# A change to a kernel

A Trainium2 kernel in Tile. Each change is traced through the code before it is run; then its result is given, and at the end why.

## The inputs

From the reference program:

~~~python
D_MODEL = 1024
BATCH = 1
SEQ = 256
DEPTH = 2
DEC_BATCH = 8
DEC_SEQ = 8
PAST_LEN = 2048
PAGE_SIZE = 128
MIX = D_MODEL
G_A = MIX // 4
G_B = MIX // 4
G_C = MIX // 4
G_D = MIX // 4
N_MIXERS = 4
HEAD_DIM = 64
A_HEADS = G_A // HEAD_DIM
CHUNK = 128
POOL_WINDOWS = (2, 4, 8, 16)
POOL_GROUPS = len(POOL_WINDOWS)
POOL_GDIM = G_B // POOL_GROUPS
POOL_BUF = max(POOL_WINDOWS) - 1
SCONV_W = 3
DCONV_W = 31
D_FF = 128 * ((8 * D_MODEL // 3 + 127) // 128)
N_ADA = 9
ALPHA = (2 * DEPTH) ** 0.25
BETA = (8 * DEPTH) ** -0.25
SPLIT_SIZES = (G_A, G_A, G_B, G_C, G_C, G_C, G_D, G_D)
IN_COLS = sum(SPLIT_SIZES)
SPLIT_POINTS = tuple(int(s) for s in np.cumsum(SPLIT_SIZES)[:-1])
kernel_name = "hymba_style_conv_pool_sgu_decoder_step"
_first_inputs = setup_inputs
_narrow_inputs = setup_inputs
~~~

The reference program's inputs, by name, type and shape:

~~~text
x_prompt: float32 [1, 256, 1024]
x_sample: float32 [8, 8, 1024]
state_pool: float32 [2, 8, 15, 256]
state_sconv: float32 [2, 8, 2, 256]
state_dconv: float32 [2, 8, 30, 256]
c_prompt: float32 [1, 1024]
c_sample: float32 [8, 1024]
ln_in_g: float32 [1024]
ln_in_b: float32 [1024]
w_ada: float32 [2, 1024, 9216]
b_ada: float32 [2, 9216]
ffn1_w_gate: float32 [2, 1024, 2816]
ffn1_w_up: float32 [2, 1024, 2816]
ffn1_w_down: float32 [2, 2816, 1024]
w_in: float32 [2, 1024, 2048]
sgu_ln_g: float32 [2, 256]
sgu_ln_b: float32 [2, 256]
sgu_w: float32 [2, 4, 128, 128]
sgu_b: float32 [2, 4, 128]
pool_w: float32 [2, 4, 64, 64]
pool_scale: float32 [2, 256]
sconv_w: float32 [2, 3, 256]
dconv_w: float32 [2, 31, 256]
dconv_b: float32 [2, 256]
conv_ln_g: float32 [2, 256]
conv_ln_b: float32 [2, 256]
out_norm_g: float32 [2, 1024]
w_out: float32 [2, 1024, 1024]
ffn2_w_gate: float32 [2, 1024, 2816]
ffn2_w_up: float32 [2, 1024, 2816]
ffn2_w_down: float32 [2, 2816, 1024]
post_ln_g: float32 [2, 3, 1024]
post_ln_b: float32 [2, 3, 1024]
~~~

## The kernel

This version passes the check below. Parts that the changes do not touch are left out, as marked.

~~~python
import numpy as np
import concourse.bass as bass
import concourse.tile as tile
from concourse import mybir
F32 = mybir.dt.float32
F32R = mybir.dt.float32r
AF = mybir.ActivationFunctionType
ALU = mybir.AluOpType
PSUM = bass.MemoryType.PSUM
P = 128
DM = 1024
NK = DM // P
L = 2
DFF = 2816
NF = DFF // P
NP_ = 256
NB = 8
NT_S = 8
NS = NB * NT_S
N = NP_ + NS
ALPHA = float((2 * L) ** 0.25)
EPS = 1e-5
EPS_RMS = 1e-6
POOL_BUF = 15
WIN = (2, 4, 8, 16)
TOKB = ((0, 128), (128, 256), (192, 320))
UP = 44
DN = 22
U_FFN1 = 0
U_DN1 = UP
U_IN = UP + DN
U_OUT = U_IN + 16
U_FFN2 = U_OUT + 8
U_DN2 = U_FFN2 + UP
U_LAYER = U_DN2 + DN
RAW_BUFS = 6
SPLIT_BUFS = 6
LOOKAHEAD = 4
CH = 5
AHEAD = (2, 2, 4, 4, 7, 8, 10)
START = "aawaawaawaa"
FIRST = (4, 6, 7)
Z_PRE = (5, 6, 7, 7)
Z_POST = (5, 6, 6, 8)
ADA_LN = (4, 4, 4, 4, 4)
ADA_FFN = (12, 4, 8, 0)
ADA_IN = (8, 4)
ADA_OUT = (4, 4)
RUN = 2
LN_ADA = (3, 2, 3)
PRESUB = 3
WO_ORDER = (0, 1, 3, 2, 6, 5, 4, 7)
WO_GROUPS = (2, 1, 3, 0)
TAIL_SPLIT = (1, (0, 0, 0, 0, 2, 1, 0, 0))
MIX_SEQ = """
    pool0 hc0 xb1 up0 val vstat up1 gc0 gb0 vnorm cconv0 gc1 hc1 gb1 mean cconv1 sub sq4 ada6 ctaps0 ctaps1 cgate0
    cgate1 stat4 pow4 vgain ada2 sq2 bc4 norm swish stat2 sq3 sgu pow2 pool1 ada2 stat3 bc2 pow3 poolmm mul2 hi2
    sq1 sgate bc3 lo2 sq0 ada2 stat1 mul3 hi3 pow1 ko0 stat0 lo3 pow0 bc1 mul1 ko1 hi1 lo1 step step bc0 mul0 hi0
    ada18 ko2 lo0 ko3 ko4 ko5
""".split()
MIX_OPS = [(w.rstrip("0123456789"), int("0" + w.lstrip("abcdefghijklmnopqrstuvwxyz"))) for w in MIX_SEQ]
PE_UNIT, PE_ADA, DVE_SPLIT, DVE_TAP = 3.3, 0.99, 1.15, 0.465
DVE_COST = {"pool": 3.5, "vstat": 1.3, "vnorm": 0.1, "cconv": 0.5, "ctaps": 1.2, "cgate": 0.4, "vgain": 2.0, "sgate": 1.0,
            "mul": 0.9, "lo": 0.8, "sub": 0.8, "norm": 0.8}
def _pcols():
    cols, n = {}, 0
    def add(name, w):
        nonlocal n
        cols[name] = (n, n + w)
        n += w
    add("ln_in_g", 8)
    add("ln_in_b", 8)
    for l in range(L):
        for i in range(3):
            add(f"pg{l}{i}", 8)
            add(f"pb{l}{i}", 8)
    for l in range(L):
        add(f"b_ada{l}", 72)
        add(f"ong{l}", 8)
        add(f"psc{l}", 2)
        add(f"dcb{l}", 2)
        add(f"clg{l}", 2)
        add(f"clb{l}", 2)
        add(f"scw{l}", 6)
        add(f"dcw{l}", 62)
    return cols, n
PC, PN = _pcols()
PLN = PC["b_ada0"][0]
PCHALF = PC["b_ada1"][0]
def ada_parts():
    order = [(0, part, q, 2) for q in (0, 2, 4, 6) for part in (0, 1)]
    for l in range(L):
        for part in range(9):
            if l == 0 and part < 2:
                continue
            order.append((l, part, 0, 8))
    return order
ADA = ada_parts()
ADA_PIECES = []
for _i, _p in enumerate(ADA):
    _n = _p[3] // 2
    ADA_PIECES += [(_i, _j, _n) for _j in range(_n)]
def ada_schedule():
    at = {0: 8}
    def spread(lo, hi, n):
        runs = n // RUN
        assert n == runs * RUN
        for i in range(runs):
            u = lo + (i * (hi - lo)) // runs
            at[u] = at.get(u, 0) + RUN
    for l in range(L):
        b = l * U_LAYER
        for i, u in enumerate((0, U_IN, U_FFN2)):
            if l or i:
                at[b + u] = ADA_LN[3 * l + i - 1]
        spread(b + 8, b + 62, ADA_FFN[2 * l])
        spread(b + U_IN + 6, b + U_OUT, ADA_IN[l])
        at[b + U_OUT] = ADA_OUT[l]
        spread(b + U_FFN2 + 8, b + U_LAYER - 6, ADA_FFN[2 * l + 1])
    assert sum(at.values()) == len(ADA_PIECES), (sum(at.values()), len(ADA_PIECES))
    return at
def ahead(u):
    return AHEAD[u] if u < len(AHEAD) else u + LOOKAHEAD + 1
class Stream:
    def __init__(self, kk):
        self.kk = kk
        self.total = L * U_LAYER
        self.at = ada_schedule()
        items, nsplit, na = [], 0, 0
        for c in START:
            if c == "a":
                items.append(("a", na))
                na += 1
            else:
                items.append(("w", nsplit // 2))
                nsplit += 2
        for u in range(self.total):
            for _ in range(self.at.get(u, 0) if u else 0):
                items.append(("a", na))
                na += 1
            while nsplit < min(ahead(u), self.total):
                if nsplit % 2 == 0:
                    items.append(("w", nsplit // 2))
                nsplit += 1
        self.items = items
        self.index = {it: i for i, it in enumerate(items)}
        self.left = [2 if it[0] == "w" else 1 for it in items]
        self.tiles = {}
        self.issued = 0
        self.u = -1
        self.pos = 8
        self.nsplit = 0
        self.ada_next = 0
        self.budget = 0
        self.keep = 0
        self.hold = False
        self.defer = False
        self.cur = None
        self.units = {}
        self.abg = []
        self.hook = None
    def pump(self):
        kk = self.kk
        while self.issued < len(self.items):
            i = self.issued
            if i >= RAW_BUFS and self.left[i - RAW_BUFS] > 0:
                break
            kind, n = self.items[i]
            t = kk.raw.tile([P, 2048], F32, tag="raw", name=f"raw{i}")
            src = kk.io["w_main"][n] if kind == "w" else kk.io["w_ada"][n]
            kk.nc.sync.dma_start(t, src)
            self.tiles[i] = t
            self.issued += 1
    def get(self, it):
        return self.tiles[self.index[it]]
    def done(self, it):
        i = self.index[it]
        self.left[i] -= 1
        if self.left[i] == 0:
            del self.tiles[i]
        self.pump()
    def split_hi(self, n):
        kk, out = self.kk, []
        while self.nsplit < min(n, self.total):
            s = self.nsplit
            it = ("w", s // 2)
            if self.index[it] not in self.tiles:
                break
            raw = self.get(it)[:, (s % 2) * 1024:(s % 2) * 1024 + 1024]
            hi = kk.sp.tile([P, 1024], F32R, tag="whi", name=f"whi{s}")
            lo = kk.sp.tile([P, 1024], F32R, tag="wlo", name=f"wlo{s}")
            kk.nc.scalar.copy(hi, raw)
            self.units[s] = (hi, lo)
            out.append((it, raw, hi, lo))
            self.nsplit += 1
        return out
    def split_lo(self, todo):
        for it, raw, hi, lo in todo:
            self.kk.nc.vector.tensor_tensor(lo, raw, hi, op=ALU.subtract)
            self.done(it)
    def split_until(self, n):
        while self.nsplit < min(n, self.total):
            todo = self.split_hi(self.nsplit + 1)
            assert todo
            self.split_lo(todo)
    def open_budget(self, u=None):
        self.budget += 2 * self.at.pop(self.u + 1 if u is None else u, 0)
    def ada(self, n):
        for _ in range(min(n, self.budget)):
            self.kk.ada_mm(self.ada_next)
            self.ada_next += 1
            self.budget -= 1
    def next_unit(self):
        kk = self.kk
        if not self.defer:
            kk.ada_adv(3)
        self.open_budget()
        nada = max(self.budget - self.keep, 0)
        self.ada(nada)
        kk.ada_adv(1)
        self.u += 1
        todo = [] if self.hold else self.split_hi(ahead(self.u))
        if self.hook:
            self.hook(self.u % U_LAYER - U_IN, nada / 2)
        self.split_lo(todo)
        assert self.nsplit > self.u
        for _ in range(min(2, len(self.abg))):
            self.abg.pop(0)()
        self.cur = self.units.pop(self.u)
        self.pos = 0
    def flush_abg(self, n):
        for _ in range(min(n, len(self.abg))):
            self.abg.pop(0)()
    def tile(self, n=1):
        if self.pos == 8:
            self.next_unit()
        assert self.pos + n <= 8
        hi, lo = self.cur
        a, b = self.pos * P, (self.pos + n) * P
        self.pos += n
        return hi[:, a:b], lo[:, a:b]
def sam(ap):
    return ap.rearrange("p (b t) -> p b t", t=NT_S)
class Kern:
    def __init__(self, tc, io, pools):
        self.tc = tc
        self.nc = tc.nc
        self.io = io
        self.raw, self.sp, self.c, self.t, self.ps = pools
        self.pend = []
        self.ada_done = set()
        self.tight = False
        self.st = Stream(self)
    def T(self, name, dt=F32):
        return self.big.tile([P, N], dt, tag="h", name=name)
    def mm(self, name, w=N):
        return self.ps.tile([P, w], F32, tag="mm", bufs=6, name=name)
    def rn(self, name):
        return self.ps.tile([P, 332], F32, tag="rn", bufs=2, name=name)
    def pc(self, name):
        a, b = PC[name]
        return self.par[:, a:b]
    def cbc(self, ap, n):
        return ap.unsqueeze(2).to_broadcast(list(ap.shape) + [n])
    def setup(self):
        nc, io = self.nc, self.io
        c = self.c
        xt = [self.sp.tile([P, DM], F32, tag="wlo", name=f"xt{b}") for b in range(3)]
# ... lines 269 to 271 left out
        self.cs = c.tile([P, NK, 32], F32, name="cs")
        self.par = c.tile([P, PN], F32, name="par")
        self.ident = c.tile([P, P], F32, name="ident")
        self.sel = c.tile([P, 54], F32, name="sel")
        nc.scalar.dma_start(self.cs, io["cT"])
        nc.scalar.dma_start(self.par, io["par"])
        nc.scalar.dma_start(self.ident, io["ident"])
        nc.scalar.dma_start(self.sel, io["sel"])
        self.st.pump()
        nc.scalar.activation(self.cs, self.cs, AF.Silu)
        self.o1024 = c.tile([P, P], F32, name="o1024")
        nc.vector.memset(self.o1024, 1.0 / 1024)
        self.k1024 = self.o1024[:, 0:1]
        self.o256 = c.tile([P, P], F32, name="o256")
        nc.vector.memset(self.o256, 1.0 / 256)
        self.mhalf = c.tile([P, 3], F32, name="mhalf")
        nc.vector.memset(self.mhalf, -0.5)
        for l in range(L):
            a0 = PC[f"b_ada{l}"][0]
            v = self.par[:, a0:a0 + 72].rearrange("p (i s k) -> p i s k", s=3, k=8)[:, :, 1:3, :]
            nc.vector.tensor_scalar(v, v, 1.0, None, op0=ALU.add)
        self.ada_sb = [c.tile([P, 72, 9], F32, name=f"ada{l}") for l in range(L)]
        mv = c.tile([P, 3, 2], F32, name="mvx")
        rs = c.tile([P, 6], F32, name="rsx")
        nc.vector.memset(mv, 1.0)
        for b in range(3):
            n = P if b < 2 else NS
            bs = self.t.tile([P, 2, 6], F32, tag="bsx", bufs=2, name=f"bsx{b}")
            for h in range(2):
                nc.vector.bn_stats(bs[:n, h, :], xt[b][:n, h * 512:(h + 1) * 512])
            nc.vector.bn_aggr(mv[:n, b, :], bs[:n])
        nc.vector.tensor_scalar(rs[:, 0:3], mv[:, :, 1], EPS, None, op0=ALU.add)
        nc.gpsimd.tensor_tensor(rs[:, 3:6], rs[:, 0:3], self.mhalf, op=ALU.pow)
        for b in range(3):
            n = P if b < 2 else NS
            nc.vector.tensor_scalar(xt[b][:n], xt[b][:n], mv[:n, b, 0:1], rs[:n, 3 + b:4 + b],
                                    op0=ALU.subtract, op1=ALU.mult)
        st = self.st
        st.open_budget(0)
        st.keep = 999
        zs = []
        pts = {}
        def turn(k):
            pt = pts[k] = self.mm(f"xtp{k}", 332)
            for b in range(3):
                n = P if b < 2 else NS
                nc.tensor.transpose(pt[:, b * P:b * P + n], xt[b][:n, k * P:(k + 1) * P], self.ident[:n, :n])
        def land(k):
            z = c.tile([P, N], F32, tag="res", bufs=8, name=f"x{k}")
            if k % 2:
                nc.scalar.copy(z, pts.pop(k)[:, 0:N])
            else:
                nc.vector.tensor_copy(z, pts.pop(k)[:, 0:N])
            zs.append(z)
        st.ada(2)
        self.ada_adv(1)
        st.ada(2)
        turn(0)
        turn(1)
        todo = st.split_hi(1)
        self.ada_adv(2)
        land(0)
        land(1)
        self.ada_adv(3)
        for k in range(2, 6):
            turn(k)
        return zs, todo, turn, land
    def setup2(self):
        nc, c = self.nc, self.c
        self.apar = c.tile([P, PLN], F32, name="apar")
        nc.vector.tensor_scalar(self.apar, self.par[:, :PLN], ALPHA, None, op0=ALU.mult)
        pm = self.rn("bmean")
        nc.tensor.matmul(pm[:, 0:PLN], self.o1024, self.apar, start=True, stop=True)
        t = c.tile([P, PLN], F32, name="bm")
        nc.vector.tensor_copy(t, pm[:, 0:PLN])
        v = t.rearrange("p (g k) -> p g k", k=8)
        for h in (4, 2, 1):
            nc.vector.tensor_tensor(v[:, :, 0:h], v[:, :, 0:h], v[:, :, h:2 * h], op=ALU.add)
        w = self.apar.rearrange("p (g two k) -> p g two k", two=2, k=8)[:, :, 1, :]
        m = t.rearrange("p (g two k) -> p g two k", two=2, k=8)[:, :, 1, 0]
        nc.vector.tensor_tensor(w, w, self.cbc(m, 8), op=ALU.subtract)
    def layer_consts(self, l):
        nc, io, c = self.nc, self.io, self.c
        self.wsT = c.tile([P, 4, P], F32, tag="wsT", name=f"wsT{l}")
        nc.sync.dma_start(self.wsT, io["wsT"][:, l])
        self.wsS = c.tile([P, 4, 64], F32, tag="wsS", name=f"wsS{l}")
        nc.sync.dma_start(self.wsS, io["wsS"][:, l])
        self.pw = c.tile([P, 2, P], F32, tag="pw", name=f"pw{l}")
        nc.sync.dma_start(self.pw, io["pw"][:, l])
        self.sgln = c.tile([P, 2, 256], F32, tag="sgln", name=f"sgln{l}")
        nc.sync.dma_start(self.sgln, io["sgln"][:, l])
        self.sgb = c.tile([P, 2, P], F32, tag="sgb", name=f"sgb{l}")
        nc.sync.dma_start(self.sgb, io["sgb"][:, l])
        if l == 0:
            self.inv = c.tile([P, 2, 17], F32, name="inv")
            nc.sync.dma_start(self.inv, io["inv"])
        nc.gpsimd.affine_select(self.wsT, self.wsT, pattern=[[0, 4], [1, P]], compare_op=ALU.is_ge,
                                fill=0.0, base=0, channel_multiplier=-1)
        nc.gpsimd.affine_select(self.wsS, self.wsS, pattern=[[0, 4], [8, 8], [1, 8]], compare_op=ALU.is_ge,
                                fill=0.0, base=64, channel_multiplier=-1)
    def ada_mm(self, h):
        nc = self.nc
        n, h = h // 2, h % 2
        i, j, npc = ADA_PIECES[n]
        nm = ADA[i][3]
        kn = NK // npc
        wt = self.st.get(("a", n)).rearrange("p (k c) -> p k c", k=kn)
        if (j, h) == (0, 0):
            if self.tight:
                self.ada_adv(3)
            self.ada_ps = self.rn(f"adp{n}") if nm == 2 else self.mm(f"adp{n}", 328)
        ps = self.ada_ps
        if nm == 2:
            for q in (2 * h, 2 * h + 1):
                for g in range(4):
                    k = g // 2 * 4 + q
                    nc.tensor.matmul(ps[32 * g:32 * g + 32, 0:P], self.cs[:, k, :],
                                     wt[:, k, g % 2 * P:g % 2 * P + P], start=(q == 0), stop=(q == 3))
        else:
            w, k = nm * 32, kn * j + h
            for g in range(4):
                nc.tensor.matmul(ps[32 * g:32 * g + 32, 0:w], self.cs[:, k, :], wt[:, h, g * w:(g + 1) * w],
                                 start=(k == 0), stop=(k == NK - 1))
        if h:
            self.st.done(("a", n))
            if j == npc - 1:
                self.pend.append([i, ps, None, 0])
    def ada_adv(self, stage, frm=0):
        nc = self.nc
        for e in self.pend:
            n, ps, ev, s = e
            l, part, m0, nm = ADA[n]
            ng = 2 if nm == 2 else 4
            w, nj, ne = nm // ng * P, nm // ng, 9 * ng
            sel = self.sel[:, 0:36] if ng == 4 else self.sel[:, 36:54]
            if s < frm:
                continue
            if s < 1 <= stage:
                ev = self.t.tile([P, 256], F32, tag="adev", bufs=2, name=f"adev{n}")
                nc.scalar.copy(ev[:, 0:w], ps[:, 0:w])
                e[2], e[3] = ev, 1
            if e[3] < 2 <= stage:
                for j in range(nj):
                    nc.tensor.matmul(ps[:, 256 + ne * j:256 + ne * j + ne], ev[:, j * P:(j + 1) * P], sel,
                                     start=True, stop=True)
                e[3] = 2
            if e[3] < 3 <= stage:
                m = part * 8 + m0
                a0 = PC[f"b_ada{l}"][0] + m
                o = self.ada_sb[l][:, m:m + nm, :].rearrange("p (g j) e -> p j g e", j=nj)
                b = self.par[:, a0:a0 + nm].rearrange("p (g j) -> p j g", j=nj)
                s_ = ps[:, 256:256 + ne * nj].rearrange("p (j g e) -> p j g e", j=nj, e=9)
                nc.vector.tensor_tensor(o, s_, b.unsqueeze(3).to_broadcast([P, nj, ng, 9]), op=ALU.add)
                e[3] = 3
                self.ada_done.add((l, part, m0))
        self.pend = [e for e in self.pend if e[3] < 3]
    def ada_step(self):
        for st in (3, 2, 1):
            self.ada_adv(st, st - 1)
    def modpars(self, l, i, gname, bname, ks):
        nc = self.nc
        k0, k1 = ks
        n = k1 - k0
        ada = self.ada_sb[l]
        assert all((l, 3 * i + p, k0 if (l, i) == (0, 0) else 0) in self.ada_done for p in (0, 1))
        if k0 == 0:
            self.A = self.t.tile([P, NK, 9], F32, tag="modA", bufs=2, name=f"A{l}{i}")
            self.B = self.t.tile([P, NK, 9], F32, tag="modB", bufs=2, name=f"B{l}{i}")
        s1 = self.t.tile([P, NK, 9], F32, tag="mods", bufs=1, name=f"s{l}{i}{k0}")
        sc = ada[:, (3 * i + 1) * 8 + k0:(3 * i + 1) * 8 + k1, :]
        sh = ada[:, 3 * i * 8 + k0:3 * i * 8 + k1, :]
        g = self.cbc(self.pc(gname)[:, k0:k1], 9)
        b = self.cbc(self.pc(bname)[:, k0:k1], 9)
        nc.vector.tensor_tensor(self.A[:, k0:k1], sc, g, op=ALU.mult)
        nc.vector.tensor_tensor(s1[:, :n], sc, b, op=ALU.mult)
        nc.vector.tensor_tensor(self.B[:, k0:k1], s1[:, :n], sh, op=ALU.add)
    def gate(self, l, i, half):
        assert (l, 3 * i + 2, 0) in self.ada_done
        src = self.ada_sb[l][:, (3 * i + 2) * 8:(3 * i + 3) * 8, :]
        if not half:
            return src
        G = self.t.tile([P, NK, 9], F32, tag="G", bufs=1, name=f"G{l}{i}")
        self.nc.vector.tensor_scalar(G, src, 0.5, None, op0=ALU.mult)
        return G
    def stat(self, S, col, srcs, w):
        n = len(srcs)
        for j, (a, b) in enumerate(TOKB):
            for i, src in enumerate(srcs):
                self.nc.tensor.matmul(S[:, col + j:col + j + 1], src[:, a:b], w, start=(i == 0), stop=(i == n - 1))
    def acc_init(self, nm):
        self.nm = nm
        self.qlast = None
        self.accS = self.t.tile([P, N], F32, tag="accS", bufs=1, name="S" + nm)
        self.accQ = self.t.tile([P, N], F32, tag="accQ", bufs=1, name="Q" + nm)
    def square(self, src, nm):
        q = self.t.tile([P, N], F32, tag="sq", bufs=2, name="sq" + nm)
        self.nc.scalar.activation(q, src, AF.Square)
        return q
    def acc_add(self, m, d):
        if m == 0:
            self.d0 = d
            self.nc.scalar.activation(self.accQ, d, AF.Square)
            return
        self.flush_q()
        self.qlast = (self.d0 if m == 1 else self.accS, d, self.square(d, f"{self.nm}{m}"))
    def flush_q(self):
        if self.qlast is not None:
            s, d, q = self.qlast
            self.nc.vector.tensor_tensor(self.accS, s, d, op=ALU.add)
            self.nc.vector.tensor_tensor(self.accQ, self.accQ, q, op=ALU.add)
            self.qlast = None
    def ln_finish(self, zs, ahead_=PRESUB):
        nc, st, nm = self.nc, self.st, self.nm
        V = nc.vector.tensor_tensor
        dl = zs[NK - 1]
        st.open_budget()
        n = ahead(st.u)
        def split(k):
            st.split_lo(st.split_hi(min(st.nsplit + k, n)))
        q7 = self.square(dl, nm + "7")
        V(self.accS, self.accS, dl, op=ALU.add)
        V(self.accQ, self.accQ, q7, op=ALU.add)
        todo = st.split_hi(min(st.nsplit + 1, n))
        rt, nt = self.rn("rb" + nm), self.rn("nb" + nm)
        v = self.t.tile([P, 9], F32, tag="lnv", bufs=2, name="v" + nm)
        S, Q = nt[:, 320:323], rt[:, 320:323]
        st.ada(LN_ADA[0])
        self.stat(S, 0, [self.accS], self.k1024)
        nc.vector.tensor_copy(v[:, 0:3], S)
        V(v[:, 6:9], v[:, 0:3], v[:, 0:3], op=ALU.mult)
        self.stat(Q, 0, [self.accQ], self.k1024)
        V(v[:, 3:6], Q, v[:, 6:9], op=ALU.subtract)
        nc.vector.tensor_scalar(v[:, 3:6], v[:, 3:6], 0.0, EPS, op0=ALU.max, op1=ALU.add)
        r = self.t.tile([P, 3], F32, tag="lnr", bufs=2, name="r" + nm)
        nc.gpsimd.tensor_tensor(r[:, 0:3], v[:, 3:6], self.mhalf, op=ALU.pow)
        self.bcast(v[:, 0:3], nt)
        for k in range(ahead_):
            V(zs[k], zs[k], nt[:, 0:N], op=ALU.subtract)
        st.split_lo(todo)
        st.ada(LN_ADA[1])
        self.bcast(r[:, 0:3], rt)
        self.ada_adv(1)
        split(1)
        self.ada_adv(2)
        st.ada(LN_ADA[2])
        return rt[:, 0:N], nt[:, 0:N]
    def bcast(self, r, ps):
        for j, (o, a, b) in enumerate(((0, 0, 128), (128, 0, 128), (256, 64, 128))):
            self.nc.tensor.matmul(ps[:, o:o + b - a], r[:, j:j + 1].to_broadcast([P, P]), self.ident[:, a:b],
                                  start=True, stop=True)
    def z_begin(self, zs, rb, mb, nm):
        self.zs, self.rb_, self.mb_, self.zn = zs, rb, mb, nm
        self.xhi, self.xlo = [], []
    def z_pair(self, k0, lead=False):
        nc = self.nc
        ks = (k0, k0 + 1)
        V = nc.vector.tensor_tensor
        xs, his, los = {}, {}, []
        groups = [(k0,), (k0 + 1,)] if lead else [ks]
        for k in ks:
            xs[k] = self.c.tile([P, N], F32, tag="xf", bufs=3, name=f"xf{self.zn}{k}")
            his[k] = self.c.tile([P, N], F32R, tag="xhi", bufs=8, name=f"xhi{self.zn}{k}")
        for grp in groups:
            if self.rb_ is not None:
                for k in grp:
                    if k >= PRESUB:
                        V(self.zs[k], self.zs[k], self.mb_, op=ALU.subtract)
                for k in grp:
                    V(self.zs[k], self.zs[k], self.rb_, op=ALU.mult)
            for k in grp:
                V(sam(xs[k][:, NP_:N]), sam(self.zs[k][:, NP_:N]), self.cbc(self.A[:, k, 1:9], NT_S), op=ALU.mult)
            for k in grp:
                V(sam(xs[k][:, NP_:N]), sam(xs[k][:, NP_:N]), self.cbc(self.B[:, k, 1:9], NT_S), op=ALU.add)
            first = lead and grp[0] == k0
            for k in grp:
                for o in (his, xs) if first else (xs,):
                    nc.scalar.activation(o[k][:, 0:NP_], self.zs[k][:, 0:NP_], AF.Identity,
                                         scale=self.A[:, k, 0:1], bias=self.B[:, k, 0:1])
                    if first and o is his:
                        nc.scalar.copy(his[k][:, NP_:N], xs[k][:, NP_:N])
            if not first:
                for k in grp:
                    nc.scalar.copy(his[k], xs[k])
        for k in ks:
            lo = self.c.tile([P, N], F32R, tag="xlo", bufs=8, name=f"xlo{self.zn}{k}")
            self.xhi.append(his[k])
            self.xlo.append(lo)
            los.append((lo, xs[k], his[k]))
        return los
    def z_lo(self, los):
        for lo, x, hi in los:
            self.nc.vector.tensor_tensor(lo, x, hi, op=ALU.subtract)
    def residual(self, gname, bname):
        for k in range(NK):
            z = self.zs[k]
            g0, b0 = PC[gname][0] + k, PC[bname][0] + k
            self.st.abg.append(lambda z=z, g0=g0, b0=b0: self.nc.scalar.activation(
                z, z, AF.Identity, scale=self.apar[:, g0:g0 + 1], bias=self.apar[:, b0:b0 + 1]))
        return self.zs
    def acc3(self, ps, w, x, first, last):
        (hi, lo), (xh, xl) = w, x
        mm = self.nc.tensor.matmul
        mm(ps, hi, xh, start=first, stop=False)
        mm(ps, hi, xl, start=False, stop=False)
        mm(ps, lo, xh, start=False, stop=last)
    def kouter(self, x, banks, first, last, mid=None):
        mm = self.nc.tensor.matmul
        ws = [self.st.tile() for _ in banks]
        xh, xl = x
        for w, b in zip(ws, banks):
            mm(b, w[0], xh, start=first, stop=False)
            mm(b, w[1], xh, start=False, stop=False)
        if mid:
            mid()
        for w, b in zip(ws, banks):
            mm(b, w[0], xl, start=False, stop=last)
    def xk(self, k):
        return self.xhi[k], self.xlo[k]
    def zchunk(self, nm, n, mid=None):
        st = self.st
        self.z_lo(self.z_pair(0, lead=True))
        self.ada_adv(1)
        banks = [self.mm(f"zc{nm}{i}") for i in range(n)]
        st.defer = st.hold = True
        u0 = st.u + 1
        for k in range(0, NK, 2):
            todo = st.split_hi(u0 + Z_PRE[k // 2])
            if k + 2 < NK:
                los = self.z_pair(k + 2)
                st.split_lo(todo)
                self.z_lo(los)
            else:
                st.split_lo(todo)
            st.split_until(u0 + Z_POST[k // 2])
            self.kouter(self.xk(k), banks, k == 0, False)
            if k == 2:
                st.defer = False
                self.ada_adv(3)
            if k == 4 and mid:
                mid()
            self.kouter(self.xk(k + 1), banks, False, k + 2 == NK)
        st.hold = False
        return banks
    def zchunk0(self, nm, gb, todo, turn, land):
        st = self.st
        def quarter(q):
            self.modpars(0, 0, gb[0], gb[1], (2 * q, 2 * q + 2))
            self.z_lo(self.z_pair(2 * q, lead=True))
        st.defer = True
        self.modpars(0, 0, gb[0], gb[1], (0, 2))
        los = self.z_pair(0, lead=True)
        st.split_lo(todo)
        self.z_lo(los)
        for k in range(2, 6):
            land(k)
        st.split_until(2)
        banks = [self.mm(f"zc{nm}{i}") for i in range(CH)]
        def piece():
            st.ada(2)
            self.ada_adv(1)
        for q in range(4):
            if q < 3:
                piece()
            self.kouter(self.xk(2 * q), banks, q == 0, False, piece if q < 3 else None)
            if q < 3:
                self.ada_adv(3)
                quarter(q + 1)
            self.kouter(self.xk(2 * q + 1), banks, False, q == 3)
            if q < 2:
                turn(6 + q)
                land(6 + q)
            if q < 3:
                st.split_until(FIRST[q])
        st.defer = False
        st.keep = 0
        return banks
    def proj(self, p):
        for k in range(NK):
            self.acc3(p, self.st.tile(), self.xk(k), k == 0, k == NK - 1)
        return p
    def ffn(self, nm, G, gb, mid, late, first):
        nc, st = self.nc, self.st
        hs = []
        with self.tc.tile_pool(name="h" + nm, bufs=2 * NF) as self.big:
            return self.ffn_body(nm, G, gb, mid, late, first, hs)
    def ffn_body(self, nm, G, gb, mid, late, first, hs):
        nc, st = self.nc, self.st
        def glu(m, pg, pu):
            sg = self.t.tile([P, N], F32, tag="sg", bufs=2, name=f"sg{nm}{m}")
            nc.scalar.activation(sg, pg, AF.Silu)
            nc.vector.tensor_tensor(sg, sg, pu, op=ALU.mult)
            hi = self.T(f"hh{nm}{m}", F32R)
            lo = self.T(f"hl{nm}{m}", F32R)
            nc.scalar.copy(hi, sg)
            nc.vector.tensor_tensor(lo, sg, hi, op=ALU.subtract)
            hs.append((hi, lo))
        if first:
            b = self.zchunk0(nm, gb, *first)
            self.setup2()
        else:
            b = self.zchunk(nm, CH)
        glu(0, b[0], b[1])
        glu(1, b[2], b[3])
        xs = self.residual(*gb)
        for m in range(2, NF):
# ... lines 677 to 683 left out
        for m in range(NK):
# ... lines 685 to 690 left out
            for k in range(NF):
                if m == NK - 1 and k == NF // 2:
                    late()
                self.acc3(po, st.tile(), hs[k], k == 0, k == NF - 1)
# ... lines 695 to 701 left out
    def evac(self, po, G, d, m):
        nc = self.nc
        t = self.t.tile([P, N], F32, tag="sg", bufs=2, name=f"evs{self.nm}{m}")
# ... lines 705 to 715 left out
    def rms_sq(self, nm, ys):
        out = []
        for j in range(2):
            q = self.mp.tile([P, N], F32, tag="rsq", bufs=4, name=f"sqrm{nm}{j}")
            self.nc.scalar.activation(q, ys[j], AF.Square)
            out.append(q)
        return out
    def rms_mul(self, l, grp, ys, rb):
        ong = self.pc(f"ong{l}")
        for j in range(2):
            kk = grp * 2 + j
            self.nc.vector.scalar_tensor_tensor(ys[j], ys[j], ong[:, kk:kk + 1], rb[:, 0:N], op0=ALU.mult, op1=ALU.mult)
    def rms_hi(self, l, grp, ys):
        res = []
        for j in range(2):
            if self.win_left:
                hi = self.mp.tile([P, N], F32R, tag="mhi", bufs=4, name=f"mh{l}{grp}{j}")
                lo = self.mp.tile([P, N], F32R, tag="mlo", bufs=4, name=f"ml{l}{grp}{j}")
            else:
                hi = self.c.tile([P, N], F32R, tag="xhi", bufs=8, name=f"mh{l}{grp}{j}")
                lo = self.c.tile([P, N], F32R, tag="xlo", bufs=8, name=f"ml{l}{grp}{j}")
            self.nc.scalar.copy(hi, ys[j])
            res.append((hi, lo))
        return res
    def rms_lo(self, ys, res):
        for j in range(2):
            self.nc.vector.tensor_tensor(res[j][1], ys[j], res[j][0], op=ALU.subtract)
    def mixers(self, l, gb, G, late):
        with self.tc.tile_pool(name=f"mix{l}", bufs=1) as self.mp:
            return self.mix_body(l, gb, G, late)
    def mix_body(self, l, gb, G, late):
        nc, st, io, tp, mp = self.nc, self.st, self.io, self.t, self.mp
        nm = f"m{l}"
        par = self.par
        outs = []
        V = nc.vector
        def Y(name):
            return mp.tile([P, N], F32, tag="y", bufs=8, name=name)
        eD, cD, eB, eBs, eC, eCs = [], [], [], [], [], []
        for j in range(2):
            a = mp.tile([P, 286], F32, name=f"eD{l}{j}")
            b = mp.tile([P, 40, 38], F32, tag="cD", bufs=2, name=f"cD{l}{j}")
# ... lines 758 to 761 left out
        for j in range(2):
            for lst, lss, w, nme in ((eB, eBs, 15, "b"), (eC, eCs, 2, "c")):
                a = mp.tile([P, w + NP_], F32, name=f"e{nme}{l}{j}")
                b = mp.tile([P, NB, w + 8], F32, name=f"es{nme}{l}{j}")
# ... lines 766 to 769 left out
        def sig_table():
            t = mp.tile([P, 1], F32, name=f"sgt{l}")
            nc.scalar.activation(t, self.mhalf[:, 0:1], AF.Sigmoid)
# ... lines 773 to 776 left out
        aD = [mp.tile([P, N], F32, name=f"aD{l}{j}") for j in range(2)]
        sgs = []
        for j in range(2):
            sg = tp.tile([P, N], F32, tag="sg", bufs=2, name=f"sgm{l}{j}")
# ... lines 781 to 785 left out
        def dtap0(j):
            halo = bass.AP(tensor=eD[j].tensor, offset=eD[j].offset, ap=[eD[j].ap[0], [8, 32], [1, 38]])
            nc.scalar.copy(cD[j][:, 0:32, :], halo)
            nc.scalar.activation(aD[j].rearrange("p (c t) -> p c t", t=8), cD[j][:, :, 0:8], AF.Identity,
                                 scale=par[:, w0 + j:w0 + j + 1], bias=par[:, b0 + j:b0 + j + 1])
            outs.append((io["o_dp"][l, j], eD[j][:, 256:286]))
            nc.scalar.dma_start(io["o_ds"][l, j], cD[j][:, 32:40, 8:38])
        def dtap(i, j):
            o = aD[j].rearrange("p (c t) -> p c t", t=8)
            wv = par[:, w0 + 2 * i + j:w0 + 2 * i + j + 1]
            return lambda: V.scalar_tensor_tensor(o, cD[j][:, :, i:i + 8], wv, o, op0=ALU.mult, op1=ALU.add)
        taps = [dtap(i, j) for i in range(1, 31) for j in range(2)]
        self.credit = 1.5
        def hook(u, nada):
            self.credit = min(self.credit, 1.0) + PE_UNIT + PE_ADA * nada - DVE_SPLIT
            while taps and self.credit > 0.0:
                taps.pop(0)()
                self.credit -= DVE_TAP
        st.hook = hook
        def bcopy(j, px):
            nc.scalar.copy(eB[j][:, 15:271], px[:, 0:NP_])
            nc.scalar.copy(eBs[j][:, :, 15:23], sam(px[:, NP_:N]))
            outs.append((io["o_bp"][l, j], eB[j][:, 256:271]))
            outs.append((io["o_bs"][l, j], eBs[j][:, :, 8:23]))
        yA, yB, yC, pl, gu, mix, vs = [], [], [], [], [], {}, {}
        def pool(j):
# ... lines 812 to 814 left out
            sp = [mp.tile([P, 271], F32, tag="sp", bufs=2, name=f"s{i}p{l}{j}") for i in range(2)]
            ss = [mp.tile([P, NB, 23], F32, tag="ss", bufs=2, name=f"s{i}s{l}{j}") for i in range(2)]
# ... lines 817 to 833 left out
        def pool_mm():
            for jj in range(2):
                pb = self.mm(f"pb{l}{jj}")
                nc.tensor.matmul(pb, self.pw[:, jj, :], pl[jj], start=True, stop=True)
                yb = pl[jj]
                a = PC[f"psc{l}"][0] + jj
                nc.scalar.activation(yb, pb, AF.Copy, scale=par[:, a:a + 1])
                yB.append(yb)
        vb = []
        mv = tp.tile([P, 3, 2], F32, tag="mv", bufs=1, name=f"mv{l}")
        rv = tp.tile([P, 9], F32, tag="rv", bufs=1, name=f"rva{l}")
        def value():
            pv = [self.mm(f"pv{l}{b}", 256) for b in range(3)]
            for k in range(NK):
                hi, lo = st.tile(2)
                for b, (s, e) in enumerate(TOKB):
                    f, la = k == 0, k == NK - 1
                    nc.tensor.matmul(pv[b], self.xhi[k][:, s:e], hi, start=f, stop=False)
                    nc.tensor.matmul(pv[b], self.xhi[k][:, s:e], lo, start=False, stop=False)
                    nc.tensor.matmul(pv[b], self.xlo[k][:, s:e], hi, start=False, stop=la)
            for b in range(3):
                v = mp.tile([P, 256], F32, name=f"v{l}{b}")
                nc.scalar.activation(v, pv[b], AF.Gelu)
                vb.append(v)
        def up(j):
            pu = self.proj(self.mm(f"u{l}{j}"))
            g = Y(f"gu{l}{j}")
            nc.scalar.activation(g, pu, AF.Gelu)
            gu.append(g)
        def v_stat():
            for b in range(3):
                bs = tp.tile([P, 6], F32, tag="bs", bufs=3, name=f"bs{l}{b}")
                V.bn_stats(bs, vb[b])
                V.bn_aggr(mv[:, b, :], bs)
            V.tensor_scalar(rv[:, 0:3], mv[:, :, 1], EPS, None, op0=ALU.add)
            nc.gpsimd.tensor_tensor(rv[:, 3:6], rv[:, 0:3], self.mhalf, op=ALU.pow)
        def v_norm():
            V.scalar_tensor_tensor(rv[:, 6:9], mv[:, :, 0], -1.0, rv[:, 3:6], op0=ALU.mult, op1=ALU.mult)
            for b in range(3):
                nc.scalar.activation(vb[b], vb[b], AF.Identity, scale=rv[:, 3 + b:4 + b], bias=rv[:, 6 + b:7 + b])
        def v_gain():
            for i, op in ((0, ALU.mult), (1, ALU.add)):
                for b in range(3):
                    V.tensor_tensor(vb[b], vb[b], self.sgln[:, i, :], op=op)
            outs.append((io["o_vp"][l], vb[1]))
            outs.append((io["o_vs"][l], vb[2][64:128, :]))
        pts = []
        def spatial():
            for jj in range(2):
                pt = self.mm(f"pm{l}{jj}")
                for hh in range(2):
                    h = 2 * jj + hh
                    o = pt[64 * hh:64 * hh + 64]
                    for cc in range(2):
                        nc.tensor.matmul(o[:, cc * P:(cc + 1) * P], vb[cc][:, h * 64:(h + 1) * 64],
                                         self.wsT[:, h, :], start=True, stop=True)
                    nc.tensor.matmul(o[:, NP_:N], vb[2][64:128, h * 64:(h + 1) * 64],
                                     self.wsS[64:128, h, :], start=True, stop=True)
                pts.append(pt)
        def spatial_gate():
            for jj, pt in enumerate(pts):
                y = tp.tile([P, N], F32, tag="sg", bufs=2, name=f"yA{l}{jj}")
                bP = self.sgb[:, jj, :].unsqueeze(1).to_broadcast([P, 2, P])
                bS = self.sgb[:, jj, 0:8].unsqueeze(1).to_broadcast([P, 8, 8])
                V.tensor_tensor(y[:, 0:NP_].rearrange("p (c t) -> p c t", c=2),
                                pt[:, 0:NP_].rearrange("p (c t) -> p c t", c=2), bP, op=ALU.add)
                V.tensor_tensor(sam(y[:, NP_:N]), sam(pt[:, NP_:N]), bS, op=ALU.add)
                V.tensor_tensor(gu[jj], gu[jj], y, op=ALU.mult)
                yA.append(gu[jj])
        s0 = PC[f"scw{l}"][0]
        gcs, phc, pgb = [], [], []
        def cgin(j):
            pgc = self.proj(self.mm(f"gc{l}{j}"))
            g = tp.tile([P, N], F32, tag="sg", bufs=2, name=f"gcs{l}{j}")
            nc.scalar.copy(g, pgc)
            gcs.append(g)
        def chin(j):
            phc.append(self.proj(self.mm(f"hc{l}{j}")))
        def cbin(j):
            p = self.proj(self.mm(f"gb{l}{j}"))
            g = Y(f"gbs{l}{j}")
            nc.scalar.copy(g, p)
            pgb.append(g)
        def cconv(j):
            e, es = eC[j], eCs[j]
            V.tensor_tensor(e[:, 2:258], phc[j][:, 0:NP_], gcs[j][:, 0:NP_], op=ALU.mult)
            V.tensor_tensor(es[:, :, 2:10], sam(phc[j][:, NP_:N]), sam(gcs[j][:, NP_:N]), op=ALU.mult)
            outs.append((io["o_cp"][l, j], e[:, 256:258]))
            outs.append((io["o_cs"][l, j], es[:, :, 8:10]))
            y = Y(f"yC{l}{j}")
            yC.append(y)
            wv = par[:, s0 + j:s0 + j + 1]
            nc.scalar.activation(y[:, 0:NP_], e[:, 0:NP_], AF.Copy, scale=wv)
            nc.scalar.activation(sam(y[:, NP_:N]), es[:, :, 0:8], AF.Copy, scale=wv)
        def ctaps(j):
            e, es, y = eC[j], eCs[j], yC[j]
            for i in (1, 2):
                wv = par[:, s0 + 2 * i + j:s0 + 2 * i + j + 1]
                for o, s in ((y[:, 0:NP_], e[:, i:i + NP_]), (sam(y[:, NP_:N]), es[:, :, i:i + 8])):
                    V.scalar_tensor_tensor(o, s, wv, o, op0=ALU.mult, op1=ALU.add)
        def cgate(j):
            V.tensor_tensor(yC[j], yC[j], pgb[j], op=ALU.mult)
# ... lines 936 to 942 left out
        def mx(k):
            return mix[WO_GROUPS[k // 2]][k % 2]
        def ko(k):
            if k == 0:
                banks.extend(self.mm(f"wo{l}{m}") for m in range(CH))
                self.tight = True
            self.kouter(mx(k), banks, k == 0, False)
        def mean(_):
            while taps:
                taps.pop(0)()
            rr[5] = self.rn(f"cmn{l}")
            for j in range(2):
                nc.tensor.matmul(rr[5][:, 0:N], self.o256, aD[j], start=(j == 0), stop=(j == 1))
        def sub(_):
            for j in range(2):
                V.tensor_tensor(aD[j], aD[j], rr[5][:, 0:N], op=ALU.subtract)
        def sq(grp):
            qs[grp] = self.rms_sq(f"{l}{grp}", ys[grp])
        def stat(grp):
            rr[grp] = self.rn(f"rr{l}{grp}")
            self.stat(rr[grp][:, 320:323], 0, qs[grp], self.o256[:, 0:1])
        def pw_(grp):
            v = rv_[grp] = tp.tile([P, 6], F32, tag="rmv", bufs=4, name=f"rv{l}{grp}")
            V.tensor_scalar(v[:, 0:3], rr[grp][:, 320:323], EPS if grp == 4 else EPS_RMS, None, op0=ALU.add)
            nc.gpsimd.tensor_tensor(v[:, 3:6], v[:, 0:3], self.mhalf, op=ALU.pow)
        def bc(grp):
            self.bcast(rv_[grp][:, 3:6], rr[grp])
        def mul(grp):
            self.rms_mul(l, grp, ys[grp], rr[grp])
        def hi(grp):
            mix[grp] = self.rms_hi(l, grp, ys[grp])
        def lo(grp):
            self.rms_lo(ys[grp], mix[grp])
        def norm(_):
            for j in range(2):
                V.tensor_tensor(aD[j], aD[j], rr[4][:, 0:N], op=ALU.mult)
        def swish(_):
            for j in range(2):
                g0, b0 = PC[f"clg{l}"][0] + j, PC[f"clb{l}"][0] + j
                nc.scalar.activation(aD[j], aD[j], AF.Silu, scale=par[:, g0:g0 + 1], bias=par[:, b0:b0 + 1])
        def ada(n):
            for _ in range(n):
                self.ada_step()
                st.ada(1)
        def win(fn):
            def go(arg):
                fn(arg)
                self.win_left -= 1
                if not self.win_left:
                    self.xhi, self.xlo = [], []
                    st.open_budget()
                    st.keep = 999
            return go
        def taps_(n):
            for _ in range(min(n, len(taps))):
                taps.pop(0)()
                self.credit -= DVE_TAP
# ... lines 1000 to 1008 left out
        st.ada(999)
        self.tight = False
        st.keep = 0
        self.ada_adv(3)
# ... lines 1013 to 1015 left out
        st.hook = None
        st.hold = True
        def split(n):
            st.split_until(min(st.nsplit + n, ahead(st.u) + 1))
        split(TAIL_SPLIT[0])
        late()
        for i, m in enumerate(WO_ORDER):
            po = banks[m] if m < CH else self.mm(f"wo{l}{m}")
            for k in range(6 if m < CH else 0, NK):
                self.acc3(po, st.tile(), mx(k), k == 0, k == NK - 1)
            split(TAIL_SPLIT[1][i])
            self.evac(po, Gt, xs[m], m)
            if m < NK - 1:
# ... lines 1029 to 1032 left out
        mix.clear()
        st.hold = False
        return xs
    def run(self):
# ... lines 1037 to 1039 left out
        for l in range(L):
            def late(l=l, i=1):
                self.ada_adv(3)
                if i < 3:
                    self.modpars(l, i, f"pg{l}{i - 1}", f"pb{l}{i - 1}", (0, NK))
                elif l + 1 < L:
                    self.modpars(l + 1, 0, f"pg{l}2", f"pb{l}2", (0, NK))
            if l == 0:
                self.z_begin(xs, None, None, "f0")
            else:
                self.z_begin(xs, *self.ln_finish(xs), f"f{l}")
            xs = self.ffn(f"f{l}", lambda: self.gate(l, 0, True), (gname, bname),
                          lambda: self.layer_consts(l), late, rest if l == 0 else None)
            gname, bname = f"pg{l}0", f"pb{l}0"
            self.z_begin(xs, *self.ln_finish(xs), f"m{l}")
            xs = self.mixers(l, (gname, bname), lambda: self.gate(l, 1, False), lambda: late(i=2))
            gname, bname = f"pg{l}1", f"pb{l}1"
            self.z_begin(xs, *self.ln_finish(xs), f"h{l}")
            xs = self.ffn(f"h{l}", lambda: self.gate(l, 2, True), (gname, bname), lambda: None,
                          lambda: late(i=3), None)
            gname, bname = f"pg{l}2", f"pb{l}2"
# ... lines 1061 to 1071 left out
def tile_trunk(tc, io):
    with tc.tile_pool(name="raw", bufs=RAW_BUFS) as raw, \
         tc.tile_pool(name="sp", bufs=SPLIT_BUFS) as sp, \
         tc.tile_pool(name="c", bufs=1) as c, \
         tc.tile_pool(name="t", bufs=1) as t, \
         tc.tile_pool(name="ps", bufs=1, space=PSUM) as ps:
        with tc.manual_schedule():
            Kern(tc, io, (raw, sp, c, t, ps)).run()
def _tiles(w):
    k, m = w.shape
    return w.reshape(k // P, P, m // P, P).transpose(0, 2, 1, 3)
def _ffn_tiles(wg, wu, wd, ch):
    g, u, d = _tiles(wg), _tiles(wu), _tiles(wd)
    out = []
    head = [(w, m) for m in range(3) for w in (g, u)]
    for k in range(NK):
        out += [w[k, m] for w, m in head[:ch]]
    for w, m in head[ch:] + [(w, m) for m in range(3, NF) for w in (g, u)]:
        out += [w[k, m] for k in range(NK)]
    for m in range(NK):
        out += [d[k, m] for k in range(NF)]
    return out
def _mix_tiles(wi, wo):
# ... lines 1095 to 1104 left out
    for k in ks[:6]:
        out += [o[k, m] for m in range(CH)]
    for m in WO_ORDER:
        out += [o[k, m] for k in (ks[6:] if m < CH else ks)]
    return out
# ... lines 1110 to 1130 left out
        l, part, m0, nm = ADA[p]
# ... lines 1132 to 1136 left out
    def put(name, v):
        s, e = PC[name]
        par[:, s:e] = v.reshape(e - s, P).T
# ... lines 1140 to 1185 left out
_OUTS = {
# ... lines 1187 to 1196 left out
def kernel(**inputs):
    import concourse.bacc as _bacc
    from concourse.bass_utils import run_bass_kernel_spmd as _run
    arrays = _layout({k: np.asarray(v) for k, v in inputs.items()})
    nc = _bacc.Bacc("TRN2", target_bir_lowering=False, num_devices=1, dynamic_dma_scratch_size=1024)
    io = {}
    for name, v in arrays.items():
        io[name] = nc.dram_tensor("in_" + name, v.shape, mybir.dt.from_np(v.dtype), kind="ExternalInput").ap()
    for name, s in _OUTS.items():
        io[name] = nc.dram_tensor("out_" + name, s, F32, kind="ExternalOutput").ap()
# ... lines 1207 to 1211 left out
    def stp(v, w):
        return np.ascontiguousarray(v.reshape(L, DM // 4, w).transpose(0, 2, 1))[:, None]
    def sts(v, w):
        return np.ascontiguousarray(v.reshape(L, DM // 4, NB, w).transpose(0, 2, 3, 1))
# ... lines 1216 to 1225 left out
~~~

## The check

Each version is built for the chip and then run in the instruction-level simulator with its race detector on. The run must end, and the outputs must be finite and agree with the reference within bounds. A version can fail by a data race, a semaphore race, a deadlock, NaN or inf, wrong values, a read of memory that it has not written, or a refusal by the build. The simulator fills memory that was never written with NaN and refuses most reads of bytes that still belong to an earlier tile. Tile gives a tile its slot at its first write; tiles of one tag take their slots in the order in which the code first writes them, while other ready work may be reordered; a deadlock over slots is found when the kernel is built. The race detector takes semaphore waits and drains, with what follows from them, as order. Queue order serves between TensorE's matmuls and transposes, except in the row-tile case below; on another engine it does not order a compute instruction's write after an earlier compute instruction's read, whatever the distance. It also counts as data races, when nothing orders them, two engines on one PSUM bank and 32-partition quadrant, reads included; two matmuls from different row tiles of one tiling mode into one bank and quadrant; and two Pool instructions in which different Q7 cores both read or both write the same 16 partitions, the cores being counted from each operand's start partition. A wait on an engine's compute instruction covers its earlier compute instructions. Most reads of SBUF or PSUM bytes last written under another tensor's name are refused, padding included.

## Change 1, to the kernel above

~~~diff
--- before.py
+++ after.py
@@ -49,9 +49,9 @@
 RUN = 2
 LN_ADA = (3, 2, 3)
 PRESUB = 3
-WO_ORDER = (0, 1, 3, 2, 6, 5, 4, 7)
+WO_ORDER = (0, 5, 1, 2, 6, 3, 4, 7)
 WO_GROUPS = (2, 1, 3, 0)
-TAIL_SPLIT = (1, (0, 0, 0, 0, 2, 1, 0, 0))
+TAIL_SPLIT = (1, (0, 1, 0, 1, 0, 0, 0, 0))
 MIX_SEQ = """
     pool0 hc0 xb1 up0 val vstat up1 gc0 gb0 vnorm cconv0 gc1 hc1 gb1 mean cconv1 sub sq4 ada6 ctaps0 ctaps1 cgate0
     cgate1 stat4 pow4 vgain ada2 sq2 bc4 norm swish stat2 sq3 sgu pow2 pool1 ada2 stat3 bc2 pow3 poolmm mul2 hi2
@@ -469,11 +469,12 @@
         return q
     def acc_add(self, m, d):
         if m == 0:
-            self.d0 = d
+            self.d0, self.first = d, True
             self.nc.scalar.activation(self.accQ, d, AF.Square)
             return
         self.flush_q()
-        self.qlast = (self.d0 if m == 1 else self.accS, d, self.square(d, f"{self.nm}{m}"))
+        self.qlast = (self.d0 if self.first else self.accS, d, self.square(d, f"{self.nm}{m}"))
+        self.first = False
     def flush_q(self):
         if self.qlast is not None:
             s, d, q = self.qlast
~~~

### Trace

1. The hunks.
 - `WO_ORDER` becomes (0, 5, 1, 2, 6, 3, 4, 7). It sets the tail order of output tiles, the host weight order, and when PSUM tag `mm` tiles `wo{l}5` and `wo{l}6` are first written.
 - `TAIL_SPLIT` becomes (1, (0,1,0,1,0,0,0,0)). It moves writes of `whi`/`wlo` and the release of `raw` slots.
 - `acc_add` picks its first operand by a new flag `self.first` instead of `m == 1`; it touches `accS`, `accQ`, `sq`.

2. Do weights still meet their tiles? The host emits `for k in ks[:6]: out += [o[k, m] for m in range(CH)]`, then `for m in WO_ORDER: ... (ks[6:] if m < CH else ks)`. The device runs `kouter` for k = 0..5 over 5 banks (30 tiles), then takes 2 tiles for m < 5 and 8 otherwise, in the same `WO_ORDER`. The total is 30 + 5·2 + 3·8 = 64 tiles, which is 8 units. Both sides read one constant and each m occurs once. Closed. Bank m starts at k = 6 with `start` false; m = 5, 6, 7 start at k = 0 with `start` true.

3. PSUM slots: can `wo{l}5` starve while banks 0..4 are open? Tag `mm` has 6 slots. The gate and ada tiles end before the tail: `st.ada(999)` then `self.ada_adv(3)`. Do ada tiles stay half filled? The schedule counts are 8, 12, 4, 8, 4, 4, 4, then 4, 8, 4, 4, 4, 4, and 0, summing to 72 = 8 + 28 + 36, all in whole groups of 4 pieces. No part is left open.
 If the free slot is the sixth, m = 5 takes it. If slots rotate after one ada tile, m = 5 takes bank 0's slot, whose `evac` is issued at i = 0. m = 6 at i = 4 would then want bank 1's (evacuated at i = 2), and m = 7 bank 2's (i = 3). Each releasing reader is earlier in the code. No slot cycle follows.

4. Weight splitting, with u0 the first out unit. After 30 tiles, u = u0+3, pos 6, and ordinary lookahead (`u + LOOKAHEAD + 1`) gives nsplit = u0+8. This takes `hold` as false, as `zchunk` leaves it.
 - `split(1)`: nsplit u0+9, cap `ahead(u)+1` = u0+9. Unit u0+8 reuses the slot of u0+2, finished.
 - i=0: pos 8. i=1 (m=5): unit u0+4, pos 8; split one, cap u0+10, nsplit u0+10. Unit u0+9 reuses the slot of u0+3, whose last matmuls are issued.
 - i=2: unit u0+5, pos 2. i=3: pos 4; split one, cap u0+11, nsplit u0+11. Unit u0+10 reuses u0+4, finished at i=1.
 - i=4 (m=6): unit u0+6, pos 4. i=5: pos 6. i=6: pos 8. i=7: unit u0+7, pos 8.
 `assert self.nsplit > self.u` holds throughout: u0+11 against u0+7.

5. Does `assert todo` in `split_until` hold? The pair (u0+10, u0+11) is raw item i; items i-1..i-3 are pairs 8, 6, 4, and i-4..i-7 the four ada pieces of `U_OUT`. Item i is issued once i-6 is done, which `st.ada(999)` ensures. The raw tile is present.

6. The old tail ended at nsplit = u0+12, the new one at u0+11. What does `ln_finish` do? `n = ahead(st.u)` = u0+12, so `split_hi(min(st.nsplit + 1, n))` now splits unit u0+11 into the slot of u0+5, finished at i=4. Its low half waits until after `st.ada(LN_ADA[0])`. Can that starve an ada tile? The four pieces are items i+1..i+4, needing items i-5..i-2 done, all finished. Item i itself gates only i+6. `LN_ADA` takes 3+2+3 = 8 halves, exactly four pieces. The raw tile u0+11 reads cannot be replaced before `split_lo`. Afterwards nsplit is u0+12, as before, for `zchunk`.

7. The accumulator. At m = 0: d0 = xs[0], `first` true. At m = 5: nothing to flush, `qlast` = (d0, xs[5], square), `first` false. At m = 1: the flush writes accS = xs[0] + xs[5] as its first write; later ones use accS. Without the flag, m = 5 would read unwritten `accS`; the flag closes this. In the FFN, order 0, 1, 2 gives the old behaviour. m = 7 stays last, matching `dl = zs[NK - 1]`. `self.first` collides with no other attribute in the printed class.

8. Left out: `evac` and the lines after `if m < NK - 1:`. Whether the residual scaling of xs[5] is issued before its evacuation rests on unseen lines too. In the printed scheme `next_unit` pops two of the eight per unit, so four units suffice if they are queued early in the mixer.

9. Everything traced closes. The riskiest access is the first write of `accS` at the second tile, closed by `self.d0 if self.first`; next is `wo{l}5` among five open banks, closed by the drained ada tiles. The forecast is a pass.

Verdict before the run: it passes the check (chance of passing: 89 in 100).

### Result

The version passed the check. It also gave the right result on a Trainium2 chip.

## Why change 1 passed

A near version read memory that it had not written, or went out of bounds:

~~~text
RuntimeError: Attempt to read data for sbuf tensor Sm0_4114 (id: 540) accessed memory that's potentially conflicting with
  - Sf0_2068 (line 464, 
~~~

From that version to this one:

~~~diff
--- before.py
+++ after.py
@@ -470,9 +470,10 @@
     def acc_add(self, m, d):
         if m == 0:
-            self.d0 = d
+            self.d0, self.first = d, True
             self.nc.scalar.activation(self.accQ, d, AF.Square)
             return
         self.flush_q()
-        self.qlast = (self.d0 if m == 1 else self.accS, d, self.square(d, f"{self.nm}{m}"))
+        self.qlast = (self.d0 if self.first else self.accS, d, self.square(d, f"{self.nm}{m}"))
+        self.first = False
     def flush_q(self):
         if self.qlast is not None:
~~~

The order change makes tile 5 the second one handed to `acc_add`, and `accS` is not initialised by any memset. Its first write is in `flush_q`, `self.accS = s + d`, so `s` must be the first tile on that trip.

The new line `self.d0 if self.first else self.accS` ties this to arrival, not to m. At m = 5 it takes `d0`, the flag falls, and the next flush writes `accS` from xs[0] and xs[5] before anything reads it.

The near version kept `self.d0 if m == 1`. At m = 5 that test is false, so the flush reads `accS` under its new name before any write. The message fits: `Sm0` is the name `acc_init` gives `accS` for the first mixer, and the bytes still belong to `Sf0`, the previous tile of that one-slot tag. The FFN visits 0, 1, 2 in order, so only the mixer tail meets it.

The deciding rule is the checker's refusal to read another tile's bytes, seen in the message. Even had the read been allowed, the later m = 1 flush would have overwritten `accS` with d0 + xs[1], losing xs[5].

The weight order is safe because the host packing and the device loop use one `WO_ORDER`. The new splits stay within six slots: units u0+9, u0+10 and u0+11 reuse those of finished units u0+3, u0+4 and u0+5.

The trace in hindsight. The forecast was right. Step 7 decided it: it followed m = 0, 5, 1, found the first write of `accS`, and named the unwritten read that the old test would cause, which the near run then showed. Recounted: 30 + 10 + 24 = 64 tiles, 72 ada pieces, and nsplit u0+9, u0+10, u0+11 in the tail, then u0+12 in `ln_finish`. Step 8 rested on the left-out `evac` and the lines after `if m < NK - 1:`, and step 4 assumed that `hold` stays false until the tail; the pass and the right chip result settle both doubts for this input. Step 3 left the slot rotation open, and covered both cases.

To carry over. When a change reorders the tiles fed to a running sum that has no initialising write, check that the first-use test follows arrival order and not a fixed index, and that the first write comes before any read under the new tile name.
